# Expert weight streaming in the MoE stage: the transfers, their semaphores, their placement and the host-side weight layout

A Trainium2 kernel in raw Bass, reviewed for correctness before it was run.

## The reference

~~~python
import math
import jax, jax.numpy as jnp
from jax import lax
import numpy as np
D_MODEL = 1024
BATCH = 1
SEQ = 256
DEPTH = 1
N_META = 16
CONV_CH = D_MODEL
CONV_WIDTH = 31
RET_HEADS = 4
RET_DK = 256
RET_DV = 512
RET_CHUNK = 128
ROPE_BASE = 10000.0
COLS_CONV = 2 * CONV_CH
COLS_Q = RET_HEADS * RET_DK
COLS_K = RET_HEADS * RET_DK
COLS_V = RET_HEADS * RET_DV
COLS_G = RET_HEADS * RET_DV
COLS_GATE = 2 * D_MODEL
PROJ_COLS = COLS_CONV + COLS_Q + COLS_K + COLS_V + COLS_G + COLS_GATE
N_EXPERTS = 32
TOP_K = 4
D_EXPERT = D_MODEL
SWIGLU_LIMIT = 7.0
SWIGLU_ALPHA = 1.702
EXPERT_BLOCK = 128
EPS = 1e-5
kernel_name = "hybrid_conv_retention_moe_block"
def rmsnorm(x, w):
    x32 = x.astype(jnp.float32)
    y = x32 * lax.rsqrt(jnp.mean(x32 * x32, axis=-1, keepdims=True) + EPS)
    return (y * w.astype(jnp.float32)).astype(x.dtype)
def layernorm(x, w, b):
    x32 = x.astype(jnp.float32)
    mu = jnp.mean(x32, axis=-1, keepdims=True)
    xc = x32 - mu
    y = xc * lax.rsqrt(jnp.mean(xc * xc, axis=-1, keepdims=True) + EPS)
    return (y * w.astype(jnp.float32) + b.astype(jnp.float32)).astype(x.dtype)
def rotary(x, positions):
    d = x.shape[-1]
    inv_freq = ROPE_BASE ** (-jnp.arange(0, d, 2, dtype=jnp.float32) / d)
    ang = positions.astype(jnp.float32)[:, None] * inv_freq[None, :]
    cos = jnp.cos(ang)[None, :, None, :]
    sin = jnp.sin(ang)[None, :, None, :]
    x32 = x.astype(jnp.float32)
    x1, x2 = x32[..., : d // 2], x32[..., d // 2:]
    return jnp.concatenate([x1 * cos - x2 * sin, x2 * cos + x1 * sin], axis=-1)
def causal_depthwise_conv(u, w, b):
    out = lax.conv_general_dilated(
        u, w[:, None, :].astype(u.dtype), window_strides=(1,),
        padding=[(CONV_WIDTH - 1, 0)],
        dimension_numbers=("NWC", "WIO", "NWC"),
        feature_group_count=u.shape[-1])
    return out + b
def chunkwise_retention(q, k, v):
    Bsz, L, H, _ = q.shape
    C = RET_CHUNK
    pad = C - N_META
    padf = lambda t: jnp.pad(t.astype(jnp.float32), ((0, 0), (pad, 0), (0, 0), (0, 0)))
    q, k, v = padf(q), padf(k), padf(v)
    Lp = L + pad
    nC = Lp // C
    q = q.reshape(Bsz, nC, C, H, RET_DK)
    k = k.reshape(Bsz, nC, C, H, RET_DK)
    v = v.reshape(Bsz, nC, C, H, RET_DV)
    log_gamma = jnp.log1p(-jnp.exp2(-5.0 - jnp.arange(H, dtype=jnp.float32)))
    idx = jnp.arange(C, dtype=jnp.float32)
    diff = idx[:, None] - idx[None, :]
    decay_in = jnp.where(diff[None] >= 0,
                         jnp.exp(log_gamma[:, None, None] * jnp.maximum(diff, 0.0)[None]), 0.0)
    zeta = jnp.exp(log_gamma[None, :] * (C - 1 - idx)[:, None])
    xi = jnp.exp(log_gamma[None, :] * (idx + 1.0)[:, None])
    chunk_decay = jnp.exp(log_gamma * C)
    scores = jnp.einsum("bnihd,bnjhd->bnhij", q, k) * decay_in[None, None]
    inner = jnp.einsum("bnhij,bnjhe->bnihe", scores, v)
    kz = k * zeta[None, None, :, :, None]
    def step(R, inp):
        qc, kc, vc = inp
        cross = jnp.einsum("bihd,bhde->bihe", qc, R)
        R = R * chunk_decay[None, :, None, None] + jnp.einsum("bjhd,bjhe->bhde", kc, vc)
        return R, cross
    R0 = jnp.zeros((Bsz, H, RET_DK, RET_DV), jnp.float32)
    _, cross = lax.scan(step, R0, (q.transpose(1, 0, 2, 3, 4),
                                   kz.transpose(1, 0, 2, 3, 4),
                                   v.transpose(1, 0, 2, 3, 4)))
    cross = cross.transpose(1, 0, 2, 3, 4) * xi[None, None, :, :, None]
    y = (inner + cross).reshape(Bsz, Lp, H, RET_DV)
    return y[:, pad:]
def token_mixer(h, w_in, dw_w, dw_b, ln_w, ln_b, w_conv_out, b_conv_out, gn_w, w_ret_out, w_mix_out):
    Bsz, L, _ = h.shape
    z = h @ w_in
    splits = np.cumsum([COLS_CONV, COLS_Q, COLS_K, COLS_V, COLS_G]).tolist()
    z_conv, z_q, z_k, z_v, z_g, z_gate = jnp.split(z, splits, axis=-1)
    a, b = jnp.split(z_conv, 2, axis=-1)
    u = a * jax.nn.sigmoid(b)
    u = causal_depthwise_conv(u, dw_w, dw_b)
    u = jax.nn.silu(layernorm(u, ln_w, ln_b))
    y_conv = u @ w_conv_out + b_conv_out
    pos = jnp.arange(L)
    q = rotary(z_q.reshape(Bsz, L, RET_HEADS, RET_DK), pos) * (RET_DK ** -0.5)
    k = rotary(z_k.reshape(Bsz, L, RET_HEADS, RET_DK), pos)
    v = z_v.reshape(Bsz, L, RET_HEADS, RET_DV)
    y = chunkwise_retention(q, k, v)
    mu = jnp.mean(y, axis=-1, keepdims=True)
    yc = y - mu
    y = yc * lax.rsqrt(jnp.mean(yc * yc, axis=-1, keepdims=True) + EPS)
    y = y.reshape(Bsz, L, RET_HEADS * RET_DV) * gn_w.astype(jnp.float32)
    y_ret = (jax.nn.silu(z_g.astype(jnp.float32)) * y).astype(h.dtype) @ w_ret_out
    g_a, g_b = jnp.split(z_gate, 2, axis=-1)
    merged = jax.nn.sigmoid(g_a) * y_conv + jax.nn.sigmoid(g_b) * y_ret
    return merged @ w_mix_out
def moe_ffn(xn, w_router, b_router, w_gate_up, b_gate_up, w_down, b_down):
    Bsz, L, D = xn.shape
    T = Bsz * L
    xt = xn.reshape(T, D)
    logits = (xt @ w_router + b_router).astype(jnp.float32)
    top_v, top_i = lax.top_k(logits, TOP_K)
    gates = jax.nn.softmax(top_v, axis=-1)
    A = T * TOP_K
    e_flat = top_i.reshape(A)
    tok_flat = jnp.arange(A, dtype=jnp.int32) // TOP_K
    w_flat = gates.reshape(A)
    order = jnp.argsort(e_flat)
    e_sorted = e_flat[order]
    counts = jnp.bincount(e_flat, length=N_EXPERTS)
    starts = jnp.cumsum(counts) - counts
    pcounts = (counts + EXPERT_BLOCK - 1) // EXPERT_BLOCK * EXPERT_BLOCK
    pends = jnp.cumsum(pcounts)
    pstarts = pends - pcounts
    dest = pstarts[e_sorted] + (jnp.arange(A) - starts[e_sorted])
    n_blocks = -(-A // EXPERT_BLOCK) + N_EXPERTS
    P = n_blocks * EXPERT_BLOCK
    row_tok = jnp.full((P,), T, jnp.int32).at[dest].set(tok_flat[order])
    row_w = jnp.zeros((P,), jnp.float32).at[dest].set(w_flat[order])
    block_e = jnp.minimum(jnp.searchsorted(pends, jnp.arange(n_blocks) * EXPERT_BLOCK, side="right"),
                          N_EXPERTS - 1)
    x_pad = jnp.concatenate([xt, jnp.zeros((1, D), xt.dtype)], axis=0)
    xs = x_pad[row_tok].reshape(n_blocks, EXPERT_BLOCK, D)
    def expert_block(args):
        xb, e = args
        hgu = xb @ w_gate_up[e] + b_gate_up[e]
        h_gate, h_up = jnp.split(hgu, 2, axis=-1)
        h_gate = jnp.minimum(h_gate, SWIGLU_LIMIT)
        h_up = jnp.clip(h_up, -SWIGLU_LIMIT, SWIGLU_LIMIT)
        act = h_gate * jax.nn.sigmoid(SWIGLU_ALPHA * h_gate) * (h_up + 1.0)
        return act @ w_down[e] + b_down[e]
    ys = lax.map(expert_block, (xs, block_e)).reshape(P, D)
    out = jax.ops.segment_sum(ys * row_w[:, None], row_tok, num_segments=T + 1)[:T]
    return out.reshape(Bsz, L, D).astype(xn.dtype)
def setup_inputs(seed: int = 0) -> dict:
    key = jax.random.key(seed)
    ks = jax.random.split(key, 24)
    f32 = jnp.float32
    nrm = lambda k, shape, scale: jax.random.normal(k, shape, f32) * scale
    gain = lambda k, shape: 1.0 + 0.02 * jax.random.normal(k, shape, f32)
    return {
        "x": jax.random.normal(ks[0], (BATCH, SEQ, D_MODEL), f32),
        "meta_tokens": nrm(ks[1], (N_META, D_MODEL), 1.0),
        "norm_mix_w": gain(ks[2], (DEPTH, D_MODEL)),
        "w_in": nrm(ks[3], (DEPTH, D_MODEL, PROJ_COLS), D_MODEL ** -0.5),
        "conv_dw_w": nrm(ks[4], (DEPTH, CONV_WIDTH, CONV_CH), CONV_WIDTH ** -0.5),
        "conv_dw_b": nrm(ks[5], (DEPTH, CONV_CH), 0.02),
        "conv_ln_w": gain(ks[6], (DEPTH, CONV_CH)),
        "conv_ln_b": nrm(ks[7], (DEPTH, CONV_CH), 0.02),
        "w_conv_out": nrm(ks[8], (DEPTH, CONV_CH, D_MODEL), CONV_CH ** -0.5),
        "b_conv_out": nrm(ks[9], (DEPTH, D_MODEL), 0.02),
        "ret_gn_w": gain(ks[10], (DEPTH, RET_HEADS * RET_DV)),
        "w_ret_out": nrm(ks[11], (DEPTH, RET_HEADS * RET_DV, D_MODEL), (RET_HEADS * RET_DV) ** -0.5),
        "w_mix_out": nrm(ks[12], (DEPTH, D_MODEL, D_MODEL), D_MODEL ** -0.5),
        "norm_ffn_w": gain(ks[13], (DEPTH, D_MODEL)),
        "w_router": nrm(ks[14], (DEPTH, D_MODEL, N_EXPERTS), D_MODEL ** -0.5),
        "b_router": nrm(ks[15], (DEPTH, N_EXPERTS), 0.01),
        "w_gate_up": nrm(ks[16], (DEPTH, N_EXPERTS, D_MODEL, 2 * D_EXPERT), D_MODEL ** -0.5),
        "b_gate_up": nrm(ks[17], (DEPTH, N_EXPERTS, 2 * D_EXPERT), 0.02),
        "w_down": nrm(ks[18], (DEPTH, N_EXPERTS, D_EXPERT, D_MODEL), D_EXPERT ** -0.5),
        "b_down": nrm(ks[19], (DEPTH, N_EXPERTS, D_MODEL), 0.02),
        "norm_final_w": gain(ks[20], (D_MODEL,)),
    }
def reference(x, meta_tokens, norm_mix_w, w_in, conv_dw_w, conv_dw_b, conv_ln_w, conv_ln_b,
              w_conv_out, b_conv_out, ret_gn_w, w_ret_out, w_mix_out, norm_ffn_w,
              w_router, b_router, w_gate_up, b_gate_up, w_down, b_down, norm_final_w):
    Bsz = x.shape[0]
    meta = jnp.broadcast_to(meta_tokens[None].astype(x.dtype), (Bsz, N_META, x.shape[-1]))
    h = jnp.concatenate([meta, x], axis=1)
    for layer in range(DEPTH):
        h = h + token_mixer(rmsnorm(h, norm_mix_w[layer]), w_in[layer], conv_dw_w[layer],
                            conv_dw_b[layer], conv_ln_w[layer], conv_ln_b[layer],
                            w_conv_out[layer], b_conv_out[layer], ret_gn_w[layer],
                            w_ret_out[layer], w_mix_out[layer])
        h = h + moe_ffn(rmsnorm(h, norm_ffn_w[layer]), w_router[layer], b_router[layer],
                        w_gate_up[layer], b_gate_up[layer], w_down[layer], b_down[layer])
    out = rmsnorm(h, norm_final_w)
    return out[:, N_META:]
_drawn_inputs = setup_inputs
def setup_inputs(seed=0):
    import zlib
    import numpy as np
    out = dict(_drawn_inputs(seed))
    spreads = {}
    factors = {'b_gate_up': 5.497, 'b_down': 6.367, 'norm_final_w': 2.958}
    for name, (base, spread) in spreads.items():
        noise = np.random.default_rng([zlib.crc32(name.encode()), seed]).standard_normal(out[name].shape)
        drawn = base * np.exp(spread * noise) if base else spread * noise
        out[name] = __import__('jax').numpy.asarray(drawn.astype(out[name].dtype))
    for name, factor in factors.items():
        out[name] = (out[name] * factor).astype(out[name].dtype)
    return out
~~~

## The kernel before

This version passed the check below.

Parts that the change does not touch are left out, as marked.

~~~python
from contextlib import ExitStack
import concourse.bass as bass
from concourse import mybir
F32 = mybir.dt.float32
I32 = mybir.dt.int32
U32 = mybir.dt.uint32
R32 = mybir.dt.float32r
BF16 = mybir.dt.bfloat16
ALU = mybir.AluOpType
ACT = mybir.ActivationFunctionType
AX_X = mybir.AxisListType.X
P = 128
D = 1024
KC = D // P
META = 16
REAL = 256
TT = REAL // P
TALL = META + REAL
TAPS = 31
PADL = TAPS - 1 - META
HEADS = 4
DK = 256
DV = 512
VC = DV // P
UNIT = 256
HID = 512
NE = 32
TOPK = 4
SLOTS = 64
MAXB = 48
LOADS = 12
AHEAD = 4
HW = KC * UNIT // 2
HS = 4
PARTS = 3
EPS = 1e-5
LIMIT = 7.0
ALPHA = 1.702
TAP0, LNW, LNB, BCO, GNW = 0, 256, 264, 272, 280
NPAR = 296
# ... lines 41 to 54 left out
def build_block(nc, a, out):
    with ExitStack() as ctx:
        def sb(name, shape, dt=F32):
            return ctx.enter_context(nc.sbuf_tensor(name, shape, dt))
        def sem(name):
            return ctx.enter_context(nc.semaphore(name))
        pb = ctx.enter_context(nc.psum_tensor("pb", [P, 8, 512], F32))
        ring = sb("ring", [P, 6, KC, UNIT])
        pair_w = sb("pair_w", [P, 2 * KC * TALL])
        parts = nc.alloc_sbuf_tensor_at("parts", [P, 2 * KC * TALL], R32, offset=nc.sbuf_base - 4 * 2 * KC * TALL)
        hx = sb("hx", [P, TT, D])
# ... lines 66 to 68 left out
        scratch = sb("scratch", [P, 11296])
        split_w = sb("split_w", [P, 2 * HS * HW])
        whi = nc.alloc_sbuf_tensor_at("whi", [P, HS, HW], R32, offset=nc.sbuf_base - 8 * HS * HW)
        wlo = nc.alloc_sbuf_tensor_at("wlo", [P, HS, HW], R32, offset=nc.sbuf_base - 4 * HS * HW)
# ... lines 73 to 97 left out
        def pair_of(rows, n):
            views = [parts[0:rows, pair_at[0] + c * n:pair_at[0] + (c + 1) * n] for c in range(2)]
            pair_at[0] += 2 * n
            return views
        nhi, nlo = (v.rearrange("p (k n) -> p k n", k=KC) for v in pair_of(P, KC * TALL))
        gslot = stat[:, 21:22]
# ... lines 104 to 106 left out
        hotT = ubuf[:, 1536:1536 + REAL]
        flat = scratch[:, :]
        at = [0]
        def tmp(*shape):
            n = 1
            for s in shape:
                n *= s
            v = flat[:, at[0]:at[0] + n]
            at[0] += n
            assert at[0] <= 11296
            if len(shape) == 2:
                v = v.rearrange("p (a b) -> p a b", a=shape[0])
            return v
        decay = tmp(HEADS, TALL)
        cos = tmp(TALL)
# ... lines 122 to 134 left out
        sigb = tmp(2, TALL)
        dflat = flat[:, early:]
        hm = dflat[:, 0:D]
        xn = dflat[:, D:4 * D].rearrange("p (a b) -> p a b", a=3)
        wmb = dflat[:, 4 * D:5 * D]
        prow = dflat[:, 5 * D:5 * D + 384].rearrange("p (a b) -> p a b", a=3)
        junk1 = dflat[:, 5 * D + 384:6 * D + 384]
        sq = flat[:, 0:KC * REAL].rearrange("p (a b) -> p a b", a=KC)
        sga = flat[:, 4096:4096 + KC * REAL].rearrange("p (a b) -> p a b", a=KC)
        sgb = flat[:, 6144:6144 + KC * REAL].rearrange("p (a b) -> p a b", a=KC)
        rflat = rT[:, :, :].rearrange("p a b -> p (a b)")
        lnd = flat[:, KC * REAL:(KC + 1) * REAL].rearrange("p (t n) -> p t n", t=TT)
        brows = rflat[0:3 * NE, 0:3 * D]
        gatehot = flat[:, 0:TT * SLOTS].rearrange("p (a b) -> p a b", a=TT)
        hg = flat[0:SLOTS, 256:256 + HID]
        hu = flat[0:SLOTS, 768:768 + HID]
        sig = flat[0:SLOTS, 1280:1280 + HID]
        gates = flat[:, 1792:1792 + REAL]
        pick = flat[:, 2048:3072]
        act = pick[0:SLOTS, :].rearrange("p (s n) -> p s n", s=2)
        at[0] = 3072
        wr = tmp(KC, NE)
        brb, nblk, pend = tmp(NE), tmp(NE), tmp(NE)
        lg, mask, gdense, slot = (tmp(TT, NE) for _ in range(4))
        top, topf, gate4 = tmp(TT, 8), tmp(TT, TOPK), tmp(TT, TOPK)
        assert at[0] <= 4096
        xres = ring[:, 5, :, :].rearrange("p a b -> p (a b)").rearrange("p (a b) -> p a b", a=TT)
        x3 = flat[:, 8192:8192 + PARTS * TT * D // 2].bitcast(BF16).rearrange("p (q a b) -> p q a b", q=PARTS, a=TT)
        junk2 = rflat[:, 4096:5120]
        xn2 = yret[:, :, :].rearrange("p a b -> p (a b)").rearrange("p (a b) -> p a b", a=TT)
        xn2T = ring[:, 4, :, :]
        osb = rflat[:, KC * REAL:2 * KC * REAL].rearrange("p (a b) -> p a b", a=TT)
        nwb = cv[:, :, :].rearrange("p a b -> p (a b)").rearrange("p (a b) -> p a b", a=2)
        x_in, meta_in, wmb_in = sem("x_in"), sem("meta_in"), sem("wmb_in")
        eid_in, par_in, bias_in, tab_in, rout_in, nwb_in = (sem(n) for n in ("eid_in", "par_in", "bias_in", "tab_in", "rout_in", "nwb_in"))
        landed = [sem(f"landed{s}") for s in range(6)]
        e_in = [sem(f"e_in{s}") for s in range(LOADS)]
        e_first = [sem(f"e_first{s}") for s in range(AHEAD)]
        consts = sem("consts")
        masked = sem("masked")
        cols = sem("cols")
        colse = sem("colse")
        a_full, b_full = sem("a_full"), sem("b_full")
        a_free, b_free = sem("a_free"), sem("b_free")
        sq_done, vr_done, pow_done, xn_done = (sem(n) for n in ("sq_done", "vr_done", "pow_done", "xn_done"))
        sig_done = sem("sig_done")
        conv_step = sem("conv_step")
        nlo_done = sem("nlo_done")
        m_hi, m_lo = sem("m_hi"), sem("m_lo")
        m_used = sem("m_used")
        rope_done, rope_step = sem("rope_done"), sem("rope_step")
        vt_done, v_done = sem("vt_done"), sem("v_done")
        sc_done, s_done, y_done = sem("sc_done"), sem("s_done"), sem("y_done")
        gn_step, gv_done, gp_done, yn_done = sem("gn_step"), sem("gv_done"), sem("gp_done"), sem("yn_done")
        yt_done, rt_done = sem("yt_done"), sem("rt_done")
        sum1, sum2, sum3 = sem("sum1"), sem("sum2"), sem("sum3")
        xc_done, lsq_done, lnv_done, lnp_done, lnd_done, lnx_done, ln_done = (
            sem(n) for n in ("xc_done", "lsq_done", "lnv_done", "lnp_done", "lnd_done", "lnx_done", "ln_done"))
        gb_done, merged = sem("gb_done"), sem("merged")
# ... lines 194 to 196 left out
        rank_step = sem("rank_step")
        w_used = sem("w_used")
        lgt_read = sem("lgt_read")
        hid_done = sem("hid_done")
# ... lines 201 to 211 left out
        w_ro = a["w_ret_out"][0].rearrange("(k p) n -> p k n", p=P)
        w_mo = a["w_mix_out"][0].rearrange("(k p) n -> p k n", p=P)
        w_gu, w_dn = a["w_gate_up"], a["w_down"]
        def expert_src(e, of, i):
            if isinstance(e, int):
                return of[e, i, :, :]
            return of[bass.ds(e, 1), i, :, :].rearrange("o p n -> p (o n)")
        UC = D // UNIT
        U_A, U_B = 0, UC
        U_Q, U_K, U_V, U_G, U_GA, U_GB = 2 * UC, 3 * UC, 4 * UC, 6 * UC, 8 * UC, 9 * UC
        GATE0 = 2 * UC + 6 * HEADS
        RET0, CONV0 = GATE0 + 2 * UC, GATE0 + 3 * UC
        LRET, LCONV, LMIX = RET0, RET0 + 2 * UC, RET0 + 3 * UC
        def place(u):
            s = (u + 4) % 6
            return s, sum(1 for v in range(u + 1) if (v + 4) % 6 == s)
        def bank_sems(f):
            return (b_full, b_free) if f % 2 else (a_full, a_free)
        def m_raw(u, c):
            s = place(u)[0]
            return ring[:, s, :, :].rearrange("p a b -> p (a b)")[:, c * HW:(c + 1) * HW]
        def first_place(n):
            return split_w[:, n * 2 * D:(n + 1) * 2 * D]
        def place_at(n):
            if n < 2:
                return pair_w[:, n * 2 * D:(n + 1) * 2 * D]
            if n < 4:
                return rflat[:, (n - 2) * 2 * D:(n - 1) * 2 * D]
            if n in (6, 7):
                return flat[:, 4096 + (n - 6) * 2 * D:4096 + (n - 5) * 2 * D]
            return ring[:, n - 4 if n < 6 else n - 6, :, :].rearrange("p a b -> p (a b)")
        block = ctx.enter_context(nc.Block())
        @block.sync
        def _(sp):
            def load(u, src, col):
                s = place(u)[0]
                if u >= 6:
                    before_ = u - 6
                    if before_ < RET0:
                        sp.wait_ge(m_lo, 2 * before_ + 2)
                    elif before_ < LMIX:
                        f = RET0 + (before_ - LRET) // 2 if before_ < LCONV else CONV0 + before_ - LCONV
                        sp.wait_ge(bank_sems(f)[0], 2 * (f // 2) + 2)
                sp.dma_start(ring[:, s, :, :], src[:, :, col * UNIT:col * UNIT + UNIT]).then_inc(landed[s], 16)
            def first_unit(n):
                sp.dma_start(first_place(n), expert_src(0, w_gu, n)).then_inc(e_first[n], 16)
            def unit(n, e, of, i):
                sp.dma_start(place_at(n), expert_src(e, of, i)).then_inc(e_in[n], 16)
            xr = a["x"][0].rearrange("(t p) n -> p t n", p=P)
            sp.dma_start(hm[0:META, :], a["meta_tokens"]).then_inc(meta_in, 16)
            sp.dma_start(hx[:, 0, :], xr[:, 0, :]).then_inc(x_in, 16)
            sp.dma_start(wmb, a["norm_mix_w"][0:1, :].to_broadcast([P, D])).then_inc(wmb_in, 16)
            sp.dma_start(hx[:, 1, :], xr[:, 1, :]).then_inc(x_in, 16)
            for i in range(UC):
                load(2 * i, w_in, U_B + i)
                load(2 * i + 1, w_in, U_A + i)
            for h in range(HEADS):
                u = 2 * UC + 6 * h
                load(u, w_in, U_Q + h)
                load(u + 1, w_in, U_K + h)
                for c in range(2):
                    load(u + 2 + c, w_in, U_V + 2 * h + c)
                for c in range(2):
                    load(u + 4 + c, w_in, U_G + 2 * h + c)
            for g in range(UC):
                load(GATE0 + 2 * g, w_in, U_GA + g)
                load(GATE0 + 2 * g + 1, w_in, U_GB + g)
            for r in range(UC):
                if r == 3:
                    sp.wait_ge(a_full, RET0)
                    sp.wait_ge(b_full, RET0)
                    for n in range(AHEAD):
                        first_unit(n)
                    unit(0, 0, w_gu, 4)
                    unit(1, 0, w_gu, 5)
                load(LRET + 2 * r, w_ro[:, 0:KC, :], r)
                load(LRET + 2 * r + 1, w_ro[:, KC:2 * KC, :], r)
            for i in range(UC):
                load(LCONV + i, w_co, i)
            for n in range(UC):
                if n == 2:
                    sp.wait_ge(a_full, CONV0)
                    sp.wait_ge(b_full, CONV0)
                    unit(2, 0, w_gu, 6)
                    unit(3, 0, w_gu, 7)
                load(LMIX + n, w_mo, n)
            sp.wait_ge(a_full, 48)
            sp.wait_ge(b_full, 48)
            sp.dma_start(wr, a["w_router"][0].rearrange("(k p) n -> p k n", p=P)).then_inc(rout_in, 16)
            sp.dma_start(brb, a["b_router"][0:1, :].to_broadcast([P, NE])).then_inc(rout_in, 16)
            sp.dma_start(nwb[:, 0, :], a["norm_ffn_w"][0:1, :].to_broadcast([P, D])).then_inc(nwb_in, 16)
            sp.dma_start(nwb[:, 1, :], a["norm_final_w"].rearrange("(o n) -> o n", o=1)[0:1, :]
                         .to_broadcast([P, D])).then_inc(nwb_in, 16)
            unit(4, 0, w_dn, 0)
            unit(5, 0, w_dn, 1)
            sp.wait_ge(merged, KC)
            unit(6, 1, w_gu, 0)
            unit(7, 1, w_gu, 1)
            sp.wait_ge(a_full, 49)
            unit(8, 1, w_gu, 2)
            sp.wait_ge(a_full, 50)
            unit(9, 1, w_gu, 3)
            sp.wait_ge(b_full, 50)
            sp.wait_ge(lgt, 2)
            unit(10, 0, w_dn, 2)
            sp.wait_ge(x3_rdy, TT + PARTS - 1)
            unit(11, 0, w_dn, 3)
            sp.wait_ge(table_done, 4)
            rounds = sp.value_load(nblocks[0:1, 0:1], min_val=NE - 2, max_val=MAXB - 3)
            last = sp.value_load(nblocks[0:1, 1:2], min_val=NE - 1, max_val=MAXB - 2)
            def reload(b, n, e, of, j):
                sp.wait_ge(w_used, LOADS * b + (n + AHEAD + 1))
                unit(n, e, of, j)
            with sp.Fori(0, rounds) as b:
                e0 = sp.value_load(table[0:1, bass.ds(b + 2, 1)], min_val=0, max_val=NE - 1)
                e1 = sp.value_load(table[0:1, bass.ds(b + 3, 1)], min_val=0, max_val=NE - 1)
                for n in range(4):
                    reload(b, n, e0, w_gu, 4 + n)
                for n in range(4, 6):
                    reload(b, n, e0, w_dn, n - 4)
                for n in range(6, 10):
                    reload(b, n, e1, w_gu, n - 6)
                for n in range(10, 12):
                    reload(b, n, e0, w_dn, n - 8)
            el = sp.value_load(table[0:1, bass.ds(last + 1, 1)], min_val=0, max_val=NE - 1)
            for n in range(4):
                reload(rounds, n, el, w_gu, 4 + n)
            for n in range(4, 8):
                reload(rounds, n, el, w_dn, n - 4)
            outr = out[0].rearrange("(t p) n -> p t n", p=P)
            for t in range(TT):
                sp.wait_ge(out_rdy, t + 1)
                sp.dma_start(outr[:, t, :], osb[:, t, :]).then_inc(out_in, 16)
            sp.wait_ge(out_in, 16 * TT)
        @block.gpsimd
        def _(pool):
            pool.memset(ident[:, :], 0.0).then_inc(consts, 1)
            pool.memset(ones[:, :], 1.0).then_inc(consts, 1)
            pool.memset(before[:, :], 1.0).then_inc(consts, 1)
            pool.memset(mhalf[:, :], -0.5).then_inc(consts, 1)
            pool.wait_ge(consts, 3)
            pool.affine_select(out=ident[:, :], in_=ident[:, :], compare_op=ALU.not_equal, fill=1.0,
                               base=0, pattern=[[-1, P]], channel_multiplier=1).then_inc(masked, 1)
            pool.affine_select(out=before[:, :], in_=before[:, :], compare_op=ALU.is_gt, fill=0.0,
                               base=0, pattern=[[1, P]], channel_multiplier=-1).then_inc(masked, 1)
            pool.iota(iota_s[:, :], [[1, SLOTS]], base=1, channel_multiplier=0,
                      allow_small_or_imprecise_dtypes=True).then_inc(consts, 1)
            pool.iota(iota_e[:, :], [[1, NE]], base=0, channel_multiplier=0,
                      allow_small_or_imprecise_dtypes=True).then_inc(consts, 1)
            pool.iota(iota_b[:, :], [[1, MAXB]], base=0, channel_multiplier=0,
# ... lines 362 to 366 left out
            def rsqrt(o, v, n):
                return pool.tensor_tensor(o, v, mhalf[0:v.shape[0], 0:1].to_broadcast([v.shape[0], n]), ALU.pow)
            pool.wait_ge(consts, 4)
            for t in range(3):
                rows = META if t == 2 else P
                pool.wait_ge(vr_done, t + 1)
                rsqrt(stat[0:rows, 6 + t:7 + t], stat[0:rows, 3 + t:4 + t], 1).then_inc(pow_done, 1)
# ... lines 374 to 385 left out
        def _(pe):
            def copyT(o, i, n):
                return pe.transpose(o, i, ident[0:n, 0:n])
            pe.wait_ge(masked, 2)
            pe.wait_ge(par_in, 16 * 7)
            for r, n in enumerate((P, P, NPAR - 2 * P)):
                copyT(pb[:, 0, r * P:r * P + n], prow[0:n, r, :], n).then_inc(cols, 1)
            for t in (0, 1, 2):
                pe.wait_ge(xn_done, t + 1)
                n = META if t == 2 else P
                for k in range(KC):
                    o = pb[:, 1, k * META:(k + 1) * META] if t == 2 else pb[:, 4 + 2 * t + k // 4, (k % 4) * P:(k % 4 + 1) * P]
                    ins = copyT(o, xn[0:n, t, k * P:(k + 1) * P], n)
                ins.then_inc(cols, 1)
            pe.wait_ge(nlo_done, 3)
            def project(u, f, rhs):
# ... lines 402 to 405 left out
                for j in range(2):
                    for k in range(KC):
                        ins = pe.matmul(pb[:, 2 * (f % 2) + j, 0:REAL], ring[:, s, k, j * P:(j + 1) * P], rhs[:, k, :],
                                        start=(k == 0), stop=(k == KC - 1))
                    ins.then_inc(full, 1)
            def split_project(n, odd, fill, bank, t0, free, full):
                pe.wait_ge(free, 2 * fill)
                for c in range(2):
                    pe.wait_ge(m_lo, n + c)
                    x = 2 * odd + c
                    for j in range(2):
                        for k in range(KC // 2):
                            wh, wl = (w[:, x, k * UNIT + j * P:k * UNIT + (j + 1) * P] for w in (whi, wlo))
                            first, last = c == 0 and k == 0, c == 1 and k == KC // 2 - 1
                            kc = c * KC // 2 + k
                            o, xh, xl = pb[:, bank + j, 0:TALL - t0], nhi[:, kc, t0:TALL], nlo[:, kc, t0:TALL]
                            pe.matmul(o, wh, xh, start=first, stop=False)
                            pe.matmul(o, wh, xl, start=False, stop=False)
                            ins = pe.matmul(o, wl, xh, start=False, stop=last)
# ... lines 425 to 428 left out
            with pe.Fori(0, 4) as i:
                split_project(4 * i + 1, 0, i + 1, 0, 0, a_free, a_full)
                split_project(4 * i + 3, 1, i + 1, 2, 0, b_free, b_full)
            def turn_y(h1):
# ... lines 433 to 438 left out
            with pe.Fori(0, HEADS) as h:
                split_project(12 * h + 17, 0, 3 * h + 5, 0, META, a_free, a_full)
                split_project(12 * h + 19, 1, 3 * h + 5, 2, 0, b_free, b_full)
                split_project(12 * h + 21, 0, 3 * h + 6, 0, 0, a_free, a_full)
                turn_y(h + 1)
                split_project(12 * h + 23, 1, 3 * h + 6, 2, 0, b_free, b_full)
                split_project(12 * h + 25, 0, 3 * h + 7, 0, META, a_free, a_full)
                pe.wait_ge(a_free, 6 * h + 14)
                pe.wait_ge(b_free, 6 * h + 14)
# ... lines 448 to 474 left out
            for g in range(UC):
                split_project(2 * GATE0 + 4 * g + 1, 0, g + 17, 0, META, a_free, a_full)
                split_project(2 * GATE0 + 4 * g + 3, 1, g + 17, 2, META, b_free, b_full)
                if g == 0:
# ... lines 479 to 484 left out
            for r in range(UC):
# ... lines 486 to 491 left out
                for j in range(2):
                    for k in range(2 * KC):
                        s = place(LRET + 2 * r + k // KC)[0]
                        ins = pe.matmul(pb[:, 2 * (f % 2) + j, 0:REAL], ring[:, s, k % KC, j * P:(j + 1) * P],
                                        rT[:, VC + k, :], start=(k == 0), stop=(k == 2 * KC - 1))
                    ins.then_inc(full, 1)
# ... lines 498 to 512 left out
            for n in range(UC):
                s, use = place(LMIX + n)
                pe.wait_ge(landed[s], 16 * use)
                for t in range(TT):
                    for k in range(KC):
                        ins = pe.matmul(pb[:, n, t * UNIT:(t + 1) * UNIT], yret[:, k, t * P:(t + 1) * P],
                                        ring[:, s, k, :], start=(k == 0), stop=(k == KC - 1))
                ins.then_inc((a_full, b_full)[n // 2], 1)
            for t in range(TT):
                pe.wait_ge(xn_done, 4 + t)
# ... lines 523 to 526 left out
            for t in range(TT):
                pe.wait_ge(x2e, t + 1)
                for k in range(KC):
                    ins = pe.matmul(pb[:, 4 + t, 0:NE], xn2T[:, k, t * P:(t + 1) * P], wr[:, k, :],
                                    start=(k == 0), stop=(k == KC - 1))
                ins.then_inc(lgt, 1)
            pe.wait_ge(route, 2)
            pe.wait_ge(lgt_read, 2)
            pe.matmul(pb[:, 6, 0:NE], before[:, :], mask[:, 0, :], start=True, stop=True).then_inc(rank_step, 1)
            pe.matmul(pb[:, 6, NE:2 * NE], before[:, :], mask[:, 1, :], start=True, stop=False).then_inc(rank_step, 1)
            pe.matmul(pb[:, 6, NE:2 * NE], ones[:, :], mask[:, 0, :], start=False, stop=True).then_inc(rank_step, 1)
            pe.matmul(pb[:, 6, 2 * NE:3 * NE], ones[:, :], mask[:, 0, :], start=True, stop=False).then_inc(rank_step, 1)
            pe.matmul(pb[:, 6, 2 * NE:3 * NE], ones[:, :], mask[:, 1, :], start=False, stop=True).then_inc(rank_done, 1)
            def gather():
                for k in range(KC):
                    for n in range(PARTS * TT):
                        ins = pe.matmul(pb[:, 7, k * SLOTS:(k + 1) * SLOTS], x3[:, n % PARTS, n // PARTS, k * P:(k + 1) * P],
                                        onehot[:, n // PARTS, :], start=(n == 0), stop=(n == PARTS * TT - 1))
                ins.then_inc(gathered, 1)
            def unit_of(n, turn):
                if turn is None:
                    pe.wait_ge(e_first[n], 16)
                    w = first_place(n)
                else:
                    pe.wait_ge(e_in[n], 16 * turn + 16)
                    w = place_at(n)
                return w.rearrange("p (k n) -> p k n", k=2)
            def hidden(s, n0, turn, n=None):
                bank = 4 + s
                if n is not None:
                    pe.wait_ge(min_rdy, n)
                    pe.wait_ge(clip_rdy, n)
                for u in range(2):
                    pe.matmul(pb[u * SLOTS:(u + 1) * SLOTS, bank, :], pick_e[:, :],
                              bias3[:, u * D + s * HID:u * D + (s + 1) * HID],
                              start=True, stop=False, skip_group_check=True)
                for i in range(4):
                    w = unit_of(n0 + i, turn)
                    for k in range(2):
                        for u in range(2):
                            ins = pe.matmul(pb[u * SLOTS:(u + 1) * SLOTS, bank, :], xT[:, 2 * i + k, :],
                                            w[:, k, u * HID:(u + 1) * HID], start=False,
                                            stop=(i == 3 and k == 1), skip_group_check=True)
                    ins.then_inc(w_used, 1)
            def turn_act(s, n):
                pe.wait_ge(act_rdy, n)
                for c in range(4):
                    o, i = pb[:, 7, c * SLOTS:(c + 1) * SLOTS], act[:, s, c * P:(c + 1) * P]
                    if c:
                        ins = pe.transpose(o, i, ident[0:SLOTS, 0:SLOTS])
                    else:
                        pe.matmul(o, i, ident[0:SLOTS, 0:SLOTS], start=True, stop=True)
                ins.then_inc(turned, 1)
            def down(s, n0, turn):
                for i in range(2):
                    w = unit_of(n0 + i, turn)
                    for k in range(2):
                        for c in range(2):
                            ins = pe.matmul(pb[c * SLOTS:(c + 1) * SLOTS, 6, :], actT[:, s, 2 * i + k, :],
                                            w[:, k, c * HID:(c + 1) * HID], start=False,
                                            stop=(s == 1 and i == 1 and k == 1), skip_group_check=True)
                    ins.then_inc(w_used, 1)
                return ins
            def down_bias():
                for c in range(2):
                    ins = pe.matmul(pb[c * SLOTS:(c + 1) * SLOTS, 6, :], pick_e[:, :],
                                    bias3[:, 2 * D + c * HID:2 * D + (c + 1) * HID],
                                    start=True, stop=False, skip_group_check=True)
                ins.then_inc(sel_used, 1)
# ... lines 596 to 601 left out
            def scatter(stop):
                for t in range(TT):
                    for c in range(2):
                        rows = slice(c * SLOTS, (c + 1) * SLOTS)
                        ins = pe.matmul(pb[:, 2 * t + c, :], hotT[rows, t * P:(t + 1) * P], ysb[rows, :],
                                        start=False, stop=stop, skip_group_check=True)
                return ins
            pe.wait_ge(x3_rdy, TT + PARTS - 1)
            pe.wait_ge(hot_rdy, 2)
# ... lines 611 to 655 left out
        def _(sc):
# ... lines 657 to 663 left out
            for t in range(3):
                rows_ = META if t == 2 else P
                if t == 2:
                    sc.wait_ge(meta_in, 16)
                else:
                    sc.wait_ge(x_in, 32)
                if t:
                    sc.wait_ge(sq_done, t)
                sc.activation(junk1[0:rows_, :], hm[0:META, :] if t == 2 else hx[:, t, :], ACT.Square,
                              accum_out=stat[0:rows_, t:t + 1]).then_inc(sq_done, 1)
            for q in range(3):
# ... lines 675 to 682 left out
            def high(u, c):
# ... lines 684 to 686 left out
                if u >= 2:
                    if c == 0:
                        sc.wait_ge(m_used, u - 1)
                    else:
                        sc.wait_ge(bank_sems(u)[0], 2 * (u // 2))
                sc.activation(whi[:, 2 * (u % 2) + c, :], m_raw(u, c), ACT.Copy).then_inc(m_hi, 1)
# ... lines 693 to 698 left out
            for t in range(3):
                sc.wait_ge(cols, 4 + t)
                if t < 2:
                    src = pb[:, 4 + 2 * t:6 + 2 * t, :].rearrange("p b (k n) -> p (b k) n", n=P)
                    dst = nhi[:, :, META + t * P:META + (t + 1) * P]
                else:
                    src = pb[:, 1, 0:KC * META].rearrange("p (k n) -> p k n", n=META)
                    dst = nhi[:, :, 0:META]
# ... lines 707 to 709 left out
            for i in range(UC):
# ... lines 711 to 713 left out
                for j in range(2):
                    sc.wait_ge(a_full, u + (1 + j))
                    sc.activation(sigb[:, j, :], pb[:, j, 0:TALL], ACT.Sigmoid).then_inc(a_free, 1)
                high(u + 2, 1)
# ... lines 718 to 722 left out
            for h in range(HEADS):
# ... lines 724 to 726 left out
                for j in range(2):
                    sc.wait_ge(a_full, 6 * h + (9 + j))
                    sc.activation(qraw[:, j, :], pb[:, j, 0:REAL], ACT.Copy).then_inc(a_free, 1)
                high(u + 2, 1)
# ... lines 731 to 747 left out
                for j in range(2):
                    sc.wait_ge(a_full, 6 * h + (13 + j))
                    sc.activation(sg[:, j, :], pb[:, j, 0:REAL], ACT.Silu).then_inc(a_free, 1)
                high(u + 6, 1)
# ... lines 752 to 813 left out
            def weigh(b, used):
                sc.wait_ge(w_used, used)
                sc.wait_ge(scat_done, b + 1)
                sc.wait_ge(gslot_rdy, b + 1)
# ... lines 818 to 839 left out
        def _(dve):
# ... lines 841 to 879 left out
            def gated_input(i):
                for j in range(2):
                    dve.wait_ge(b_full, 2 * i + (1 + j))
                    dve.wait_ge(a_free, 2 * i + (3 + j))
                    dve.tensor_tensor(upad[:, 2 * i + j, PADL:PADL + TALL], pb[:, 2 + j, 0:TALL],
                                      sigb[:, j, :], ALU.mult).then_inc(b_free, 1)
            def convolve(first, last):
                for q in range(first, last):
                    i, w, j = q // (2 * TAPS), q % (2 * TAPS) // 2, q % 2
# ... lines 889 to 913 left out
            def gate_y(h):
# ... lines 915 to 917 left out
                for c in range(VC):
                    dve.wait_ge(yt_done, 4 * h1 - (2 if c < 2 else 0))
                    w = par[:, GNW + h * VC + c:GNW + h * VC + c + 1]
                    dve.scalar_tensor_tensor(out=rT[:, (h + 1) * VC + c, :],
# ... lines 922 to 1067 left out
            for n in range(UC):
                dve.wait_ge((a_full, b_full)[n // 2], 49 + n % 2)
                o = hx[:, :, n * UNIT:(n + 1) * UNIT]
                dve.tensor_tensor(o, o, pb[:, n, :].rearrange("p (t n) -> p t n", t=TT), ALU.add).then_inc(h2_done, 1)
# ... lines 1072 to 1131 left out
            def pick_rows(b):
                col = tabf[:, b:b + 1] if isinstance(b, int) else tabf[:, bass.ds(b, 1)]
                dve.tensor_scalar(pick_e[:, :], eid[:, :], col, None, ALU.is_equal).then_inc(sel_rdy, 1)
            def tokens(n):
# ... lines 1136 to 1155 left out
            def gate_rows(n, e):
                first = isinstance(e, int)
                for t in range(TT):
                    dve.tensor_scalar(gatehot[:, t, :], iota_s[:, :], slot[:, t, e:e + 1] if first else slotc[:, t:t + 1],
                                      gdense[:, t, e:e + 1] if first else gdense[:, t, bass.ds(e, 1)],
                                      ALU.is_equal, ALU.mult).then_inc(gh_rdy, 1)
                dve.wait_ge(gh_rdy, 2 * n + 2)
            def next_rows(n, e):
                if isinstance(e, int):
                    here, ahead = slot[:, :, e:e + 1], off[:, n:n + 1]
                else:
                    here, ahead = slot[:, :, bass.ds(e, 1)], off[:, bass.ds(n, 1)]
                dve.tensor_scalar(slotc[:, :].rearrange("p (t o) -> p t o", o=1), here, ahead, None,
# ... lines 1169 to 1173 left out
            def activate(s, n, used):
                dve.wait_ge(w_used, used)
                if not isinstance(n, int):
                    dve.wait_ge(act_rdy, n - 1)
# ... lines 1178 to 1191 left out
            with dve.Fori(0, last) as b:
                e1 = dve.value_load(table[0:1, bass.ds(b + 2, 1)], min_val=0, max_val=NE - 1)
                e2 = dve.value_load(table[0:1, bass.ds(b + 3, 1)], min_val=0, max_val=NE - 1)
                activate(1, 2 * b + 2, LOADS * b + 8)
                tokens(b + 2)
                dve.wait_ge(sel_used, b + 1)
                pick_rows(b + 1)
                slots_hot(b)
                gate_rows(b + 1, e1)
                next_rows(b + 2, e2)
                activate(0, 2 * b + 3, LOADS * b + 14)
            activate(1, 2 * last + 2, LOADS * last + 8)
            slots_hot(last)
            for t in range(TT):
                variance(t, P, 6 + t)
            for t in range(TT):
                dve.wait_ge(pow_done, 6 + t)
                dve.scalar_tensor_tensor(out=osb[:, t, :], in0=pb[:, 2 * t:2 * t + 2, :].rearrange("p a b -> p (a b)"),
                                         scalar=stat[:, 6 + t:7 + t], in1=nwb[:, 1, :], op0=ALU.mult,
                                         op1=ALU.mult).then_inc(out_rdy, 1)
NAMES = ["x", "meta_tokens", "norm_mix_w", "w_in", "conv_dw_w", "conv_dw_b", "conv_ln_w", "conv_ln_b", "w_conv_out",
         "b_conv_out", "ret_gn_w", "w_ret_out", "w_mix_out", "norm_ffn_w", "w_router", "b_router", "w_gate_up",
         "b_gate_up", "w_down", "b_down", "norm_final_w"]
def shape_tables():
    import numpy as np
    f = np.float32
    inv = (f(10000.0) ** (-np.arange(0, DK, 2, dtype=f) / f(DK))).astype(f)
    ang = (inv[:, None] * np.arange(TALL, dtype=f)[None, :]).astype(f)
    lg = np.log1p(-np.exp2(-5.0 - np.arange(HEADS)))
    n = np.arange(TALL)[None, :] - np.arange(P)[:, None]
    dec = np.where(n[:, None, :] >= 0, np.exp(lg[None, :, None] * np.maximum(n, 0)[:, None, :]), 0.0) * DK ** -0.5
    rows = np.arange(P)
    eid = np.where(rows < 3 * NE, rows % NE, -1).astype(f)[:, None].repeat(SLOTS, 1)
    return {"eid": np.ascontiguousarray(eid), "cos": np.cos(ang).astype(f), "sin": np.sin(ang).astype(f), "decay": np.ascontiguousarray(dec.astype(f))}
def expert_units(w_gate_up, w_down):
    gu = w_gate_up[0].reshape(NE, 4, 2, P, 2, 2, HID).transpose(0, 5, 1, 3, 2, 4, 6).reshape(NE, 8, P, 2 * D)
    dn = w_down[0].reshape(NE, 4, 2, P, D).transpose(0, 1, 3, 2, 4).reshape(NE, 4, P, 2 * D)
    return {"w_gate_up": gu, "w_down": dn}
def kernel(**inputs):
    import numpy as np
    import concourse.bacc as bacc
    from concourse.bass_utils import run_bass_kernel_spmd as run
    nc = bacc.Bacc("TRN2", target_bir_lowering=False, num_devices=1)
    arrays, aps = {}, {}
    tables = shape_tables()
    tables.update(expert_units(np.asarray(inputs["w_gate_up"]), np.asarray(inputs["w_down"])))
    for name in dict.fromkeys(NAMES + list(tables)):
        arr = np.ascontiguousarray(tables[name] if name in tables else inputs[name])
        arrays[f"in_{name}"] = arr
        aps[name] = nc.dram_tensor(f"in_{name}", arr.shape, mybir.dt.from_np(arr.dtype), kind="ExternalInput").ap()
    out = nc.dram_tensor("out_0", (1, REAL, D), F32, kind="ExternalOutput").ap()
    build_block(nc, aps, out)
    return run(nc, [arrays], core_ids=[0]).results[0]["out_0"]
~~~

## The change

The expert weights now stream in transfers twice as large: each DMA brings two neighbouring units, 16 KiB per partition, into two adjacent places. The host packs `w_gate_up` and `w_down` so that such a pair is one contiguous row per partition. One semaphore serves each pair, and a reload waits until the second unit of the pair has been used. The aim is to halve the number of expert DMAs and so their fixed cost, while the matmuls keep reading single units.

~~~diff
--- before.py
+++ after.py
@@ -167,10 +167,10 @@
         nwb = cv[:, :, :].rearrange("p a b -> p (a b)").rearrange("p (a b) -> p a b", a=2)
         x_in, meta_in, wmb_in = sem("x_in"), sem("meta_in"), sem("wmb_in")
         eid_in, par_in, bias_in, tab_in, rout_in, nwb_in = (sem(n) for n in ("eid_in", "par_in", "bias_in", "tab_in", "rout_in", "nwb_in"))
         landed = [sem(f"landed{s}") for s in range(6)]
-        e_in = [sem(f"e_in{s}") for s in range(LOADS)]
-        e_first = [sem(f"e_first{s}") for s in range(AHEAD)]
+        e_in = [sem(f"e_in{s}") for s in range(LOADS // 2)]
+        e_first = [sem(f"e_first{s}") for s in range(AHEAD // 2)]
         consts = sem("consts")
         masked = sem("masked")
         cols = sem("cols")
         colse = sem("colse")
@@ -229,18 +229,19 @@
             return (b_full, b_free) if f % 2 else (a_full, a_free)
         def m_raw(u, c):
             s = place(u)[0]
             return ring[:, s, :, :].rearrange("p a b -> p (a b)")[:, c * HW:(c + 1) * HW]
-        def first_place(n):
-            return split_w[:, n * 2 * D:(n + 1) * 2 * D]
-        def place_at(n):
+        def first_place(n, count=1):
+            return split_w[:, n * 2 * D:(n + count) * 2 * D]
+        def place_at(n, count=1):
             if n < 2:
-                return pair_w[:, n * 2 * D:(n + 1) * 2 * D]
+                return pair_w[:, n * 2 * D:(n + count) * 2 * D]
             if n < 4:
-                return rflat[:, (n - 2) * 2 * D:(n - 1) * 2 * D]
+                return rflat[:, (n - 2) * 2 * D:(n - 2 + count) * 2 * D]
             if n in (6, 7):
-                return flat[:, 4096 + (n - 6) * 2 * D:4096 + (n - 5) * 2 * D]
-            return ring[:, n - 4 if n < 6 else n - 6, :, :].rearrange("p a b -> p (a b)")
+                return flat[:, 4096 + (n - 6) * 2 * D:4096 + (n - 6 + count) * 2 * D]
+            first = n - 4 if n < 6 else n - 6
+            return ring[:, first:first + count, :, :].rearrange("p s a b -> p (s a b)")
         block = ctx.enter_context(nc.Block())
         @block.sync
         def _(sp):
             def load(u, src, col):
@@ -252,12 +253,12 @@
                     elif before_ < LMIX:
                         f = RET0 + (before_ - LRET) // 2 if before_ < LCONV else CONV0 + before_ - LCONV
                         sp.wait_ge(bank_sems(f)[0], 2 * (f // 2) + 2)
                 sp.dma_start(ring[:, s, :, :], src[:, :, col * UNIT:col * UNIT + UNIT]).then_inc(landed[s], 16)
-            def first_unit(n):
-                sp.dma_start(first_place(n), expert_src(0, w_gu, n)).then_inc(e_first[n], 16)
-            def unit(n, e, of, i):
-                sp.dma_start(place_at(n), expert_src(e, of, i)).then_inc(e_in[n], 16)
+            def first_pair(n):
+                sp.dma_start(first_place(n, 2), expert_src(0, w_gu, n // 2)).then_inc(e_first[n // 2], 16)
+            def pair(n, e, of, i):
+                sp.dma_start(place_at(n, 2), expert_src(e, of, i // 2)).then_inc(e_in[n // 2], 16)
             xr = a["x"][0].rearrange("(t p) n -> p t n", p=P)
             sp.dma_start(hm[0:META, :], a["meta_tokens"]).then_inc(meta_in, 16)
             sp.dma_start(hx[:, 0, :], xr[:, 0, :]).then_inc(x_in, 16)
             sp.dma_start(wmb, a["norm_mix_w"][0:1, :].to_broadcast([P, D])).then_inc(wmb_in, 16)
@@ -279,66 +280,57 @@
             for r in range(UC):
                 if r == 3:
                     sp.wait_ge(a_full, RET0)
                     sp.wait_ge(b_full, RET0)
-                    for n in range(AHEAD):
-                        first_unit(n)
-                    unit(0, 0, w_gu, 4)
-                    unit(1, 0, w_gu, 5)
+                    for n in range(0, AHEAD, 2):
+                        first_pair(n)
+                    pair(0, 0, w_gu, 4)
                 load(LRET + 2 * r, w_ro[:, 0:KC, :], r)
                 load(LRET + 2 * r + 1, w_ro[:, KC:2 * KC, :], r)
             for i in range(UC):
                 load(LCONV + i, w_co, i)
             for n in range(UC):
                 if n == 2:
                     sp.wait_ge(a_full, CONV0)
                     sp.wait_ge(b_full, CONV0)
-                    unit(2, 0, w_gu, 6)
-                    unit(3, 0, w_gu, 7)
+                    pair(2, 0, w_gu, 6)
                 load(LMIX + n, w_mo, n)
             sp.wait_ge(a_full, 48)
             sp.wait_ge(b_full, 48)
             sp.dma_start(wr, a["w_router"][0].rearrange("(k p) n -> p k n", p=P)).then_inc(rout_in, 16)
             sp.dma_start(brb, a["b_router"][0:1, :].to_broadcast([P, NE])).then_inc(rout_in, 16)
             sp.dma_start(nwb[:, 0, :], a["norm_ffn_w"][0:1, :].to_broadcast([P, D])).then_inc(nwb_in, 16)
             sp.dma_start(nwb[:, 1, :], a["norm_final_w"].rearrange("(o n) -> o n", o=1)[0:1, :]
                          .to_broadcast([P, D])).then_inc(nwb_in, 16)
-            unit(4, 0, w_dn, 0)
-            unit(5, 0, w_dn, 1)
+            pair(4, 0, w_dn, 0)
             sp.wait_ge(merged, KC)
-            unit(6, 1, w_gu, 0)
-            unit(7, 1, w_gu, 1)
-            sp.wait_ge(a_full, 49)
-            unit(8, 1, w_gu, 2)
+            pair(6, 1, w_gu, 0)
             sp.wait_ge(a_full, 50)
-            unit(9, 1, w_gu, 3)
+            pair(8, 1, w_gu, 2)
             sp.wait_ge(b_full, 50)
             sp.wait_ge(lgt, 2)
-            unit(10, 0, w_dn, 2)
             sp.wait_ge(x3_rdy, TT + PARTS - 1)
-            unit(11, 0, w_dn, 3)
+            pair(10, 0, w_dn, 2)
             sp.wait_ge(table_done, 4)
             rounds = sp.value_load(nblocks[0:1, 0:1], min_val=NE - 2, max_val=MAXB - 3)
             last = sp.value_load(nblocks[0:1, 1:2], min_val=NE - 1, max_val=MAXB - 2)
             def reload(b, n, e, of, j):
-                sp.wait_ge(w_used, LOADS * b + (n + AHEAD + 1))
-                unit(n, e, of, j)
+                sp.wait_ge(w_used, LOADS * b + (n + AHEAD + 2))
+                pair(n, e, of, j)
             with sp.Fori(0, rounds) as b:
                 e0 = sp.value_load(table[0:1, bass.ds(b + 2, 1)], min_val=0, max_val=NE - 1)
                 e1 = sp.value_load(table[0:1, bass.ds(b + 3, 1)], min_val=0, max_val=NE - 1)
-                for n in range(4):
-                    reload(b, n, e0, w_gu, 4 + n)
-                for n in range(4, 6):
-                    reload(b, n, e0, w_dn, n - 4)
-                for n in range(6, 10):
-                    reload(b, n, e1, w_gu, n - 6)
-                for n in range(10, 12):
-                    reload(b, n, e0, w_dn, n - 8)
+                reload(b, 0, e0, w_gu, 4)
+                reload(b, 2, e0, w_gu, 6)
+                reload(b, 4, e0, w_dn, 0)
+                reload(b, 6, e1, w_gu, 0)
+                reload(b, 8, e1, w_gu, 2)
+                reload(b, 10, e0, w_dn, 2)
             el = sp.value_load(table[0:1, bass.ds(last + 1, 1)], min_val=0, max_val=NE - 1)
-            for n in range(4):
-                reload(rounds, n, el, w_gu, 4 + n)
-            for n in range(4, 8):
-                reload(rounds, n, el, w_dn, n - 4)
+            reload(rounds, 0, el, w_gu, 4)
+            reload(rounds, 2, el, w_gu, 6)
+            reload(rounds, 4, el, w_dn, 0)
+            reload(rounds, 6, el, w_dn, 2)
             outr = out[0].rearrange("(t p) n -> p t n", p=P)
             for t in range(TT):
                 sp.wait_ge(out_rdy, t + 1)
                 sp.dma_start(outr[:, t, :], osb[:, t, :]).then_inc(out_in, 16)
@@ -544,12 +536,12 @@
                                         onehot[:, n // PARTS, :], start=(n == 0), stop=(n == PARTS * TT - 1))
                 ins.then_inc(gathered, 1)
             def unit_of(n, turn):
                 if turn is None:
-                    pe.wait_ge(e_first[n], 16)
+                    pe.wait_ge(e_first[n // 2], 16)
                     w = first_place(n)
                 else:
-                    pe.wait_ge(e_in[n], 16 * turn + 16)
+                    pe.wait_ge(e_in[n // 2], 16 * turn + 16)
                     w = place_at(n)
                 return w.rearrange("p (k n) -> p k n", k=2)
             def hidden(s, n0, turn, n=None):
                 bank = 4 + s
@@ -1223,10 +1215,10 @@
     rows = np.arange(P)
     eid = np.where(rows < 3 * NE, rows % NE, -1).astype(f)[:, None].repeat(SLOTS, 1)
     return {"eid": np.ascontiguousarray(eid), "cos": np.cos(ang).astype(f), "sin": np.sin(ang).astype(f), "decay": np.ascontiguousarray(dec.astype(f))}
 def expert_units(w_gate_up, w_down):
-    gu = w_gate_up[0].reshape(NE, 4, 2, P, 2, 2, HID).transpose(0, 5, 1, 3, 2, 4, 6).reshape(NE, 8, P, 2 * D)
-    dn = w_down[0].reshape(NE, 4, 2, P, D).transpose(0, 1, 3, 2, 4).reshape(NE, 4, P, 2 * D)
+    gu = w_gate_up[0].reshape(NE, 2, 2, 2, P, 2, 2, HID).transpose(0, 6, 1, 4, 2, 3, 5, 7).reshape(NE, 4, P, 4 * D)
+    dn = w_down[0].reshape(NE, 2, 2, 2, P, D).transpose(0, 1, 4, 2, 3, 5).reshape(NE, 2, P, 4 * D)
     return {"w_gate_up": gu, "w_down": dn}
 def kernel(**inputs):
     import numpy as np
     import concourse.bacc as bacc
~~~

## The check

The check is the build for the chip, then a run in the instruction-level simulator with its race detector on. The run must end, and the outputs must be finite and agree with the reference within bounds. The ways it can end:

A. it passes
B. a data race: two accesses to the same memory (SBUF, PSUM or DRAM) that nothing orders, a PSUM bank conflict among them
C. a semaphore race: a wait that different increments can meet, or an increment or clear that is not ordered with a wait and can change what the wait sees
D. deadlock or hang: instructions wait on each other for ever, whether the build finds the cycle, the simulator stops, or the run times out
E. NaN or inf turns up in an output or on the way
F. wrong values: finite, but they differ from the reference by more than the check allows
G. a read of memory that was never written or still holds another tile's data, or an access out of bounds
H. the build refuses the kernel: no space, an operand or instruction that the hardware rules do not allow, or a check of the builder such as low-precision accumulation
I. the chip stops the program with an error

## The review, before the run

**Reuse of a place still being read (most at stake).** Only PE reads the places, and it reports each unit with `ins.then_inc(w_used, 1)`. Four units come from `split_w`, so unit n of turn b is finished at `w_used = 12b + n + 5`. The old per-unit wait used exactly that value for every n, which fixes the order of use as 0 to 11. The DVE thresholds `LOADS * b + 8` and `+ 14` agree with it. A pair ends with unit n+1, at 12b + n + 6, and the new wait is `LOADS * b + (n + AHEAD + 2)`, the same number. For pair 10 this gives 12b + 16, the end of the turn.

**First loads over older data.**
- `first_pair` and `pair(0)` keep the `RET0` waits on both full semaphores. `pair(2)` keeps the `CONV0` waits and `pair(6)` keeps `merged >= KC`.
- `pair(4)` covers ring slots 0 and 1 (`LCONV+2`, `LCONV+3`), behind `a_full` and `b_full` at 48, as before.
- `pair(8)` covers slots 2 and 3. `LMIX` is 52, so `place` puts mix units 0 and 1 there. They finish at `a_full` 49 and 50, and the remaining wait for 50 covers both.
- `pair(10)` covers slot 4 (`xn2T`) and slot 5 (`xres`). Both `lgt >= 2` and `x3_rdy >= TT + PARTS - 1` now precede the whole transfer. Unit 10 is merely issued later.

**Arrival counts.** Each pair adds 16 to `e_in[n // 2]` once per turn, and both units wait for `16 * turn + 16`. The next increment follows `w_used`, which follows that wait, so only one transfer per semaphore is in flight. Pairs 0 to 3 get one initial load, `rounds` loop loads and one closing load. With `last = rounds + 1`, as the bounds on `nblocks` suggest, that is `last + 1` loads, or 16·last + 16. Pairs 4 and 5 are not needed in the closing turn.

**Closing turn.** The old code put `w_dn` units 0 to 3 into places 4 to 7. The new calls `reload(rounds, 4, el, w_dn, 0)` and `reload(rounds, 6, el, w_dn, 2)` do the same. The last wait is 12·rounds + 12, when unit 7 of the previous turn is done.

**Deadlock.** A pair waits one extra unit. That unit is already resident and is used directly after its partner. No unit must be reloaded before its partner is used. `x3_rdy` does not depend on unit 10.

**Addresses.** `place_at(n, 2)` gives 4096 columns: `pair_w[0:4096]` of 4352, `rflat[0:4096]`, `flat[4096:8192]`, and ring slots 0–1, 2–3, 4–5. The single-unit views used by PE are its halves at 0 and 2048. `first_place(2, 2)` ends at 8192, the width of `split_w`. `x3` starts at 8192 in `flat`, so it is not touched.

**Host layout.** The `gu` axes after reshape are expert, i_hi, i_lo, k, P, u, s, HID. The transpose gives expert, s, i_hi, P, i_lo, k, u, HID, so the pair index is 2s + i_hi = unit // 2 and the half is i_lo. Inside a half the order remains k, u, HID, as `hidden` reads it. `dn` becomes expert, i_hi, P, i_lo, k, D, which `down` reads the same way. Every `i // 2` call matches: 4→2, 6→3, 0→0, 2→1.

**DMA form.** Source and destination are both [128, 4096] fp32 with contiguous rows. This is far below the 65,535-descriptor limit that the Trainium skill's "DMA: Bandwidth & Descriptors" page gives for the SP queue. The dynamic `expert_src` still yields a two-dimensional pattern.

**Output staging.** `osb` lies on place 3. DVE waits for `LOADS * last + 8` before writing, which follows PE's use of that place and so its DMA.

**Numerics.** Same products in the same accumulation order.

**Least trust.** The `reload` threshold, because an off-by-one there would overwrite unit n+1 while PE reads it. The count above closes it. A leftover use of the old semaphore indices in unshown code is the only other doubt, and no line shown has one.

A 0.95, B 0.015, C 0.005, D 0.01, E 0.002, F 0.008, G 0.003, H 0.006, I 0.001

Forecast: A

## The result

The version passed the check. It also gave the right result on a Trainium2 chip.

## An earlier try

An earlier version of this change deadlocked:

~~~text
DeadlockException: Deadlock detected!
simulate(): machine quiescent with 54 timeline(s) still parked — deadlock:
  core 0 I-2088: parked on DeviceAcquire { device: Engine { engine: Activation, component: WAIT_STAGE }, role: OTHER, parts: DeviceParts { mask: 65535, mode: 0 } }
  core 0 I-2088: parked on SemWait { wait: SyncWait { sync_type: semaphore, id: 100, ant_name: Some("x_in"), wait_mode: sem_ge_imm, wait_value: Some(32), wait_reg: None }, receive_overhead_ns: 8 }
  core 0 I-2090: parked on DeviceAcquire { device: Engine { engine: Activation, component: WAIT_STAGE }, role: OTHER, parts: DeviceParts { mask: 65535, mode: 0 } }
  core 0 I-2618: parked on SemWait { wait: SyncWait { sync_type: semaphore, id: 102, ant_name: Some("wmb_in"), wait_mode: sem_ge_imm, wait_value: Some(16), wait_reg: None }, receive_overhead_ns: 11 }
  core 0 I-368: parked on SemWait { wait: SyncWait { sync_type: semaphore, id: 132, ant_name: Some("vr_done"), wait_mode: sem_ge_imm, wait_value: Some(1), wait_reg: None }, receive_overhead_ns: 35 }
  core 0 I-370: parked on DeviceAcquire { device: Engine { engine: Pool, component: WAIT_STAGE }, role: OTHER, parts: DeviceParts { mask: 65535, mode: 0 } }
[cut]
~~~

From that version to this one:

~~~diff
--- before.py
+++ after.py
@@ -252,18 +252,23 @@
                         sp.wait_ge(m_lo, 2 * before_ + 2)
                     elif before_ < LMIX:
                         f = RET0 + (before_ - LRET) // 2 if before_ < LCONV else CONV0 + before_ - LCONV
                         sp.wait_ge(bank_sems(f)[0], 2 * (f // 2) + 2)
                 sp.dma_start(ring[:, s, :, :], src[:, :, col * UNIT:col * UNIT + UNIT]).then_inc(landed[s], 16)
             def first_pair(n):
                 sp.dma_start(first_place(n, 2), expert_src(0, w_gu, n // 2)).then_inc(e_first[n // 2], 16)
             def pair(n, e, of, i):
                 sp.dma_start(place_at(n, 2), expert_src(e, of, i // 2)).then_inc(e_in[n // 2], 16)
+            xr = a["x"][0].rearrange("(t p) n -> p t n", p=P)
+            sp.dma_start(hm[0:META, :], a["meta_tokens"]).then_inc(meta_in, 16)
+            sp.dma_start(hx[:, 0, :], xr[:, 0, :]).then_inc(x_in, 16)
+            sp.dma_start(wmb, a["norm_mix_w"][0:1, :].to_broadcast([P, D])).then_inc(wmb_in, 16)
+            sp.dma_start(hx[:, 1, :], xr[:, 1, :]).then_inc(x_in, 16)
             for i in range(UC):
                 load(2 * i, w_in, U_B + i)
                 load(2 * i + 1, w_in, U_A + i)
             for h in range(HEADS):
                 u = 2 * UC + 6 * h
                 load(u, w_in, U_Q + h)
                 load(u + 1, w_in, U_K + h)
                 for c in range(2):
                     load(u + 2 + c, w_in, U_V + 2 * h + c)
~~~

## Which parts matter

Each of these was run through the same check:

- the change without its part at lines 171 to 172 (from `e_in = [sem(f"e_in{s}") for s in range(LOADS)]`) of the kernel before: passed the check
- the change without its part at lines 548 to 1228 (from `pe.wait_ge(e_first[n], 16)`) of the kernel before: was refused by the build ("AssertionError: in_.size() = 262144, out.size() = 524288 in_.shape = (128, 2048), out.shape = (128, 4096) /   line 1235, in kernel: build_block(nc, aps, out) /   line 245, in build_block: @block.sync")

## Why

**Reuse of a place.** PE reports each finished unit with `ins.then_inc(w_used, 1)`. The old wait for unit n of turn b was 12b + n + 5, so for unit n+1 it was 12b + n + 6. The new `LOADS * b + (n + AHEAD + 2)` is 12b + n + 6, the later of the two old waits. Keeping `AHEAD + 1` would let the DMA rewrite the second half while PE may still read it, which would be a data race (not run).

**First loads.** A doubled transfer needs the guards of both halves.
- `pair(8, 1, w_gu, 2)` covers ring slots 2 and 3. `LMIX` is 52, so `place` puts mix units 0 and 1 there, and they end at `a_full` 49 and 50. `sp.wait_ge(a_full, 50)` covers both. Issuing the pair at 49 would leave slot 3 unprotected (not run).
- `pair(10, 0, w_dn, 2)` covers `xn2T` and `xres`. It stands after both `sp.wait_ge(lgt, 2)` and `sp.wait_ge(x3_rdy, TT + PARTS - 1)`. The first half thus loads later than before. No expert call appears in the shown PE code before PE's own wait on `x3_rdy`, and the run ended.

**Arrival.** One pair adds 16 to `e_in[n // 2]` per turn, and both halves wait for `16 * turn + 16`. The next load into the pair follows `w_used`, so two transfers on one semaphore do not overlap. A PE wait still indexed by n would, for every n above 0, name another pair's semaphore or run off its shortened list (not run alone).

**Host layout and views.** The new `gu` order makes pair index 2s + i_hi, which is unit // 2, with i_lo choosing the half. `place_at(n)` for one unit still gives the matching half. Swapping i_lo and k in the transpose would keep every shape and give wrong values (not run).

**The run with lines 548 to 1228 left out.** It took away the PE index change and the new `expert_units`. The build refused it because a row of 2048 columns met a destination of 4096: `in_.shape = (128, 2048), out.shape = (128, 4096)`. This shows that here, with `expert_src` unchanged, destination and host layout must change together. It says nothing of the PE index, because the refusal came first, in the sync block.

**The run with lines 171 to 172 left out.** It passed. Shortening the two semaphore lists is not needed for correctness; the extra semaphores go unused.

**The earlier try.** It lacked the four opening DMAs of the sync engine and the `xr` line before them, and the diff shows no other difference. In code order they stand before the first `load`; the waiter is ScalarE's `sc.wait_ge(x_in, 32)` in the first of its loops that is shown. Two transfers of 16 make up that 32. Without them nothing shown increments `x_in`, and the message shows waits on `x_in` at 32 and `wmb_in` at 16 still parked. The parked wait on `vr_done` at 1 agrees with Pool's `pool.wait_ge(vr_done, t + 1)`, further down the chain. This was a missing producer, not a cycle, and the pairing logic was the same in both versions.

**Not settled.** No run varied the reload threshold or moved a first load. The calls that pass `turn` are in the lines left out, so the evidence for them is the passing runs and not a reading of the code. No timing is shown, so any gain in speed is open.

## On a chip

This version also gave the right result on a Trainium2 chip, which agrees with the simulator for the inputs tried, though a right result does not by itself rule out a fault that depends on timing; other routings of tokens to experts, and any other values of `rounds`, are not shown. The hardware hazard nearest to this change is two DMAs in flight on one semaphore, where early completions of the second can fill the count of the first, as the Trainium skill's "DMA: Bandwidth & Descriptors" page states. In the code, `reload` waits on `w_used` before each new transfer, which keeps one in flight per pair.

## The review in hindsight

The forecast of A was right. The deciding step was the count for the reload wait: "a pair ends with unit n+1, at 12b + n + 6, and the new wait is `LOADS * b + (n + AHEAD + 2)`, the same number." The work on `pair(8)` and `pair(10)` was equally concrete, since it named the ring slots and the guard of each half. The check of the transpose as 2s + i_hi covered the fault that no shape check would catch.

Two steps were thinner. The review says that the old wait "fixes the order of use as 0 to 11", which leans on the earlier version being exact. A shorter argument against overwriting needs no order of use, though it too takes the old waits as safe: each pair's new wait equals the old wait of its second unit, and that is the later of the two.

"`x3_rdy` does not depend on unit 10" was stated without a line. PE's `pe.wait_ge(x3_rdy, TT + PARTS - 1)`, with no expert call shown before it, supports it. The assumption `last = rounds + 1` was marked as an inference from the bounds, which was fair.

## What to carry to other kernels

When two transfers are merged into one, the merged transfer needs every guard that either half had, whether kept or implied by another wait, and the reload threshold must be that of the half used last. Check also that nothing which must happen before the later wait uses the half that is now delayed. Where the source expression stays as it is, change the destination width and the host layout together: the run without the new layout was refused for 2048 columns against 4096. After rearranging an issuing engine's list, match every wait on a DMA semaphore with the transfers that feed it; four lost opening loads were enough to stop the kernel while the pairing itself was sound.
